# A change to a kernel

A Trainium2 kernel in Tile. Each change is traced through the code before it is run; then its result is given, and at the end why.

## The reference

~~~python
import jax, jax.numpy as jnp
from jax import lax
import numpy as np
D_MODEL = 1024
BATCH = 1
SEQ = 2048
DEPTH = 2
HEAD_DIM = 64
N_HEADS_A = D_MODEL // HEAD_DIM
WIDTH_A = N_HEADS_A * HEAD_DIM
N_Q_HEADS_B = D_MODEL // HEAD_DIM
N_KV_HEADS_B = 4
GROUP_B = N_Q_HEADS_B // N_KV_HEADS_B
WIDTH_B = N_Q_HEADS_B * HEAD_DIM
KV_WIDTH_B = N_KV_HEADS_B * HEAD_DIM
WINDOW = 128
Q_BLOCK = 128
ROT_DIM = HEAD_DIM // 4
ROPE_THETA = 500000.0
EPS = 1e-6
N_A_LAYERS = DEPTH // 2
N_B_LAYERS = DEPTH - N_A_LAYERS
kernel_name = "yoco_fox_swa_sink_hybrid"
def rmsnorm(x, g):
    xf = x.astype(jnp.float32)
    y = xf * lax.rsqrt(jnp.mean(xf * xf, axis=-1, keepdims=True) + EPS)
    return (y * g.astype(jnp.float32)).astype(x.dtype)
def partial_rope(x, positions):
    x_rot, x_pass = x[..., :ROT_DIM], x[..., ROT_DIM:]
    half = ROT_DIM // 2
    inv_freq = jnp.power(jnp.float32(ROPE_THETA), -jnp.arange(0, ROT_DIM, 2, dtype=jnp.float32) / ROT_DIM)
    ang = positions.astype(jnp.float32)[:, None] * inv_freq[None, :]
    cos = jnp.cos(ang)[None, :, None, :]
    sin = jnp.sin(ang)[None, :, None, :]
    xr = x_rot.astype(jnp.float32)
    x1, x2 = xr[..., :half], xr[..., half:]
    rot = jnp.concatenate([x1 * cos - x2 * sin, x1 * sin + x2 * cos], axis=-1)
    return jnp.concatenate([rot.astype(x.dtype), x_pass], axis=-1)
def fox_attention(q, k, v, log_f):
    b, s, h, d = q.shape
    nb = s // Q_BLOCK
    scale = HEAD_DIM ** -0.5
    c = jnp.cumsum(log_f, axis=1)
    c_k = jnp.transpose(c, (0, 2, 1))
    q_blocks = jnp.moveaxis(q.reshape(b, nb, Q_BLOCK, h, d), 1, 0)
    c_blocks = jnp.moveaxis(c_k.reshape(b, h, nb, Q_BLOCK), 2, 0)
    k_pos = jnp.arange(s)
    def block(args):
        idx, qi, ci = args
        logits = jnp.einsum('bqhd,bkhd->bhqk', qi, k, preferred_element_type=jnp.float32) * scale
        logits = logits + ci[..., :, None] - c_k[..., None, :]
        q_pos = idx * Q_BLOCK + jnp.arange(Q_BLOCK)
        causal = k_pos[None, :] <= q_pos[:, None]
        logits = jnp.where(causal, logits, -jnp.inf)
        p = jax.nn.softmax(logits, axis=-1)
        return jnp.einsum('bhqk,bkhd->bqhd', p.astype(v.dtype), v)
    out = lax.map(block, (jnp.arange(nb), q_blocks, c_blocks))
    return jnp.moveaxis(out, 0, 1).reshape(b, s, h, d)
def swa_sink_attention(q, k, v, sinks):
    b, s, hq, d = q.shape
    hkv = k.shape[2]
    g = hq // hkv
    nb = s // WINDOW
    scale = HEAD_DIM ** -0.5
    qb = q.reshape(b, nb, WINDOW, hkv, g, d)
    pad = ((0, 0), (WINDOW, 0), (0, 0), (0, 0))
    kb = jnp.pad(k, pad).reshape(b, nb + 1, WINDOW, hkv, d)
    vb = jnp.pad(v, pad).reshape(b, nb + 1, WINDOW, hkv, d)
    k_band = jnp.concatenate([kb[:, :-1], kb[:, 1:]], axis=2)
    v_band = jnp.concatenate([vb[:, :-1], vb[:, 1:]], axis=2)
    logits = jnp.einsum('bnqhgd,bnkhd->bnhgqk', qb, k_band, preferred_element_type=jnp.float32) * scale
    diff = (jnp.arange(WINDOW)[:, None] + WINDOW) - jnp.arange(2 * WINDOW)[None, :]
    in_window = (diff >= 0) & (diff < WINDOW)
    k_abs = jnp.arange(nb)[:, None] * WINDOW + jnp.arange(2 * WINDOW)[None, :] - WINDOW
    valid = in_window[None] & (k_abs >= 0)[:, None, :]
    logits = jnp.where(valid[None, :, None, None], logits, -jnp.inf)
    sink = jnp.broadcast_to(sinks.astype(jnp.float32).reshape(1, 1, hkv, g, 1, 1), logits.shape[:-1] + (1,))
    probs = jax.nn.softmax(jnp.concatenate([logits, sink], axis=-1), axis=-1)[..., :-1]
    out = jnp.einsum('bnhgqk,bnkhd->bnqhgd', probs.astype(v.dtype), v_band)
    return out.reshape(b, s, hq, d)
def setup_inputs(seed: int = 0) -> dict:
    key = jax.random.key(seed)
    ks = jax.random.split(key, 20)
    f32 = jnp.float32
    in_a = 3 * WIDTH_A + N_HEADS_A + WIDTH_A
    in_b = WIDTH_B + WIDTH_B
    return {
        "x": jax.random.normal(ks[0], (BATCH, SEQ, D_MODEL), f32),
        "positions": jnp.arange(SEQ, dtype=jnp.int32),
        "norm_a_g": 1.0 + 0.02 * jax.random.normal(ks[1], (N_A_LAYERS, D_MODEL), f32),
        "w_in_a": jax.random.normal(ks[2], (N_A_LAYERS, D_MODEL, in_a), f32) * D_MODEL ** -0.5,
        "b_forget": 3.0 + 0.1 * jax.random.normal(ks[3], (N_A_LAYERS, N_HEADS_A), f32),
        "qnorm_a_g": 1.0 + 0.02 * jax.random.normal(ks[4], (N_A_LAYERS, HEAD_DIM), f32),
        "knorm_a_g": 1.0 + 0.02 * jax.random.normal(ks[5], (N_A_LAYERS, HEAD_DIM), f32),
        "w_out_a": jax.random.normal(ks[6], (N_A_LAYERS, WIDTH_A, D_MODEL), f32) * WIDTH_A ** -0.5,
        "kv_norm_g": 1.0 + 0.02 * jax.random.normal(ks[7], (D_MODEL,), f32),
        "w_kv": jax.random.normal(ks[8], (D_MODEL, 2 * KV_WIDTH_B), f32) * D_MODEL ** -0.5,
        "knorm_b_g": 1.0 + 0.02 * jax.random.normal(ks[9], (HEAD_DIM,), f32),
        "norm_b_g": 1.0 + 0.02 * jax.random.normal(ks[10], (N_B_LAYERS, D_MODEL), f32),
        "w_in_b": jax.random.normal(ks[11], (N_B_LAYERS, D_MODEL, in_b), f32) * D_MODEL ** -0.5,
        "qnorm_b_g": 1.0 + 0.02 * jax.random.normal(ks[12], (N_B_LAYERS, HEAD_DIM), f32),
        "sinks": 0.5 * jax.random.normal(ks[13], (N_B_LAYERS, N_Q_HEADS_B), f32),
        "w_out_b": jax.random.normal(ks[14], (N_B_LAYERS, WIDTH_B, D_MODEL), f32) * WIDTH_B ** -0.5,
    }
def reference(x, positions, norm_a_g, w_in_a, b_forget, qnorm_a_g, knorm_a_g, w_out_a,
              kv_norm_g, w_kv, knorm_b_g, norm_b_g, w_in_b, qnorm_b_g, sinks, w_out_b):
    b, s, _ = x.shape
    h = x
    k_shared = None
    v_shared = None
    for layer in range(DEPTH):
        if layer < N_A_LAYERS:
            i = layer
            u = rmsnorm(h, norm_a_g[i])
            proj = u @ w_in_a[i]
            q, k, v, f_logit, gate = jnp.split(
                proj, [WIDTH_A, 2 * WIDTH_A, 3 * WIDTH_A, 3 * WIDTH_A + N_HEADS_A], axis=-1)
            q = rmsnorm(q.reshape(b, s, N_HEADS_A, HEAD_DIM), qnorm_a_g[i])
            k = rmsnorm(k.reshape(b, s, N_HEADS_A, HEAD_DIM), knorm_a_g[i])
            v = v.reshape(b, s, N_HEADS_A, HEAD_DIM)
            log_f = jax.nn.log_sigmoid((f_logit + b_forget[i]).astype(jnp.float32))
            o = fox_attention(q, k, v, log_f).reshape(b, s, WIDTH_A)
            h = h + (o * jax.nn.silu(gate)) @ w_out_a[i]
        else:
            if layer == N_A_LAYERS:
                u_kv = rmsnorm(h, kv_norm_g)
                k_s, v_s = jnp.split(u_kv @ w_kv, [KV_WIDTH_B], axis=-1)
                k_shared = partial_rope(rmsnorm(k_s.reshape(b, s, N_KV_HEADS_B, HEAD_DIM), knorm_b_g), positions)
                v_shared = v_s.reshape(b, s, N_KV_HEADS_B, HEAD_DIM)
            j = layer - N_A_LAYERS
            u = rmsnorm(h, norm_b_g[j])
            q, gate = jnp.split(u @ w_in_b[j], [WIDTH_B], axis=-1)
            q = partial_rope(rmsnorm(q.reshape(b, s, N_Q_HEADS_B, HEAD_DIM), qnorm_b_g[j]), positions)
            o = swa_sink_attention(q, k_shared, v_shared, sinks[j]).reshape(b, s, WIDTH_B)
            h = h + (o * jax.nn.silu(gate)) @ w_out_b[j]
    return h
_drawn_inputs = setup_inputs
def setup_inputs(seed=0):
    import zlib
    import numpy as np
    out = dict(_drawn_inputs(seed))
    spreads = {}
    factors = {'norm_a_g': 8.0,
     'b_forget': 4.541,
     'qnorm_a_g': 8.0,
     'knorm_a_g': 8.0,
     'kv_norm_g': 8.0,
     'knorm_b_g': 8.0,
     'norm_b_g': 8.0,
     'qnorm_b_g': 8.0,
     'sinks': 200.0}
    for name, (base, spread) in spreads.items():
        noise = np.random.default_rng([zlib.crc32(name.encode()), seed]).standard_normal(out[name].shape)
        drawn = base * np.exp(spread * noise) if base else spread * noise
        out[name] = __import__('jax').numpy.asarray(drawn.astype(out[name].dtype))
    for name, factor in factors.items():
        out[name] = (out[name] * factor).astype(out[name].dtype)
    return out
~~~

## The kernel

This version passes the check below. Parts that the changes do not touch are left out, as marked.

~~~python
import math
from contextlib import ExitStack
from functools import partial
from itertools import cycle
import numpy as np
import concourse.bass as bass
import concourse.tile as tile
from concourse import mybir
from concourse._compat import with_exitstack
F32 = mybir.dt.float32
F32R = mybir.dt.float32r
BF16 = mybir.dt.bfloat16
I16 = mybir.dt.int16
I32 = mybir.dt.int32
AF = mybir.ActivationFunctionType
ALU = mybir.AluOpType
AX = mybir.AxisListType
PSUM = bass.MemoryType.PSUM
DRAM = bass.MemoryType.DRAM
P = 128
S = 2048
D = 1024
NTB = S // P
NDT = D // P
H = 16
HD = 64
NKV = 4
G = H // NKV
CH = 512
NCH = S // CH
EPS = 1e-6
NEG = -1e30
ROT = 16
THETA = 500000.0
V_LAG = 3
AHEAD = 13
SUM_LAG = 5
LOAD_AT = 7
PREP_AT = (284, 298)
RAW_AT = 302
KEPT = 2 * 3 * NDT
PAIRS_LOADED = 5
PAIRS_READY = 2
KV_LOAD_AT = 1
KV_SPLIT_AT = 3
NORM_AHEAD = 2
LOADED_AHEAD = 3
QK_LAG = 1
FACTOR_AT = 7
ROW_AT = 2
JOBS_AT = (0, 3, 6, 9)
MAX_AT = 5
EARLY = 24
REST_AT = 3
VECTORS_AT = 8
ANGLES_AT = 11
FORGET_AT = (1, 5, 8, 9, 10, 11)
T_LAG_B = 3
V_LAG_B = 4
O_LAG_B = 8
B_AHEAD = 8
B_LOAD_AT = 6
B_SPLIT_AT = 4
FEED_1 = 0
FEED_2 = 6
SLOTS = dict(big=8, st=4, wr=2, wh=9, wl=9, sq=2, qn=2, rows=1, rot=1, ro1=1, ro2=2)
BANKS = dict(b2=3, pa=1, pb=1)
BANKS_B = dict(b2=2, fl=1, pa=2, pb=1)
BANKS_ATT = dict(sc=3, mx=1, pa=1, pb=1, ac=1)
def r_(ap):
    return ap.bitcast(F32R)
def f_(ap):
    return ap.bitcast(F32)
class Pairs:
    def __init__(self, trunk, w):
        self.t, self.w = trunk, w
        self.tiles, self.raws, self.W, self.Y = {}, {}, {}, {}
        self.loaded = self.ready = 0
    def load(self, s, tags=("wh", "wl", "wh", "wl")):
        self.tiles[s] = [self.t.sb(tag, [P, CH]) for tag in tags]
        self.t.gated_load(s // NDT, s % NDT, self.tiles[s])
        self.loaded = s + 1
    def prepare(self, s):
        if s % 4 == 0:
            self.Y[s // 4] = self.t.sb("big", [P, 4, 2, CH], F32R)
        self.t.gated(self.y(s), self.tiles.pop(s))
        self.ready = s + 1
    def y(self, s):
        return self.Y[s // 4][:, s % 4]
    def weight_load(self, p, to=None):
        self.raws[p] = self.t.sb("st", [P, D]) if to is None else to
        self.t.nc.sync.dma_start(out=self.raws[p], in_=self.w[p * P : (p + 1) * P, :])
    def weight_split(self, p):
        nc = self.t.nc
        if p % 2 == 0:
            both = self.t.sb("big", [P, 2, 2, D], F32R)
            self.W[p], self.W[p + 1] = both[:, 0], both[:, 1]
        h, lo = (self.W[p][:, k] for k in range(2))
        raw = self.raws.pop(p)
        nc.scalar.copy(h, raw)
        nc.vector.tensor_tensor(lo, raw, f_(h), ALU.subtract)
    def step(self, s):
        while self.loaded < min(s + PAIRS_LOADED + 1, NCH * NDT):
            self.load(self.loaded)
        if self.ready < min(s + PAIRS_READY + 1, NCH * NDT):
            self.prepare(self.ready)
        if s + PAIRS_READY < NDT:
            self.weight_split(s + PAIRS_READY)
        if s + NDT // 2 < NDT:
            self.weight_load(s + NDT // 2)
class Trunk:
    def __init__(self, ctx, tc, a, out):
        self.ctx, self.tc, self.nc, self.a, self.out = ctx, tc, tc.nc, a, out
        dr = ctx.enter_context(tc.tile_pool(name="dram", bufs=1, space=DRAM))
        self.d = {
            name: dr.tile(shape, F32, name=name, tag=name)
# ... lines 117 to 135 left out
        self.const = ctx.enter_context(tc.tile_pool(name="const", bufs=1))
        self.mem = ctx.enter_context(tc.tile_pool(name="mem", bufs=1))
# ... lines 138 to 140 left out
    def sb(self, tag, shape, dt=F32, bufs=None):
        return self.mem.tile(shape, dt, name=tag, tag=tag, bufs=bufs or SLOTS[tag])
    def psum(self, banks):
        if self.acc_open is not None:
            self.acc_open.__exit__(None, None, None)
            self.acc_open = None
        if banks is not None:
            self.banks = banks
            self.acc_open = self.tc.tile_pool(
                name="acc", bufs=1, space=PSUM, reuse_waits="tile"
            )
            self.acc = self.acc_open.__enter__()
    def ps(self, tag, shape):
        return self.acc.tile(shape, F32, name=tag, tag=tag, bufs=self.banks[tag])
    def constants(self):
        nc, cp, a = self.nc, self.const, self.a
        def select(view, src, pattern, base, cm, fill):
            nc.gpsimd.affine_select(
                out=view, in_=src, pattern=pattern, compare_op=ALU.is_ge,
                fill=fill, base=base, channel_multiplier=cm,
            )
        def tile_(name, shape, dt=F32):
            return cp.tile(shape, dt, name=name, tag=name)
        self.ones = tile_("ones", [P, P])
        nc.gpsimd.memset(self.ones, 1.0)
        self.tri = tile_("tri", [P, P])
        select(self.tri, self.ones, [[1, P]], 0, -1, 0.0)
        self.ident = tile_("ident", [P, P])
        select(self.ident, self.tri, [[-1, P]], 0, 1, 0.0)
        self.fold = tile_("fold", [P, 32])
        nc.vector.tensor_tensor(self.fold, self.ident[:, :32], self.ident[:, 32:64], ALU.add)
        for c in (64, 96):
            nc.vector.tensor_tensor(self.fold, self.fold, self.ident[:, c : c + 32], ALU.add)
        nc.vector.tensor_single_scalar(self.fold, self.fold, 2.0, ALU.mult)
        self.identb = tile_("identb", [P, P], BF16)
        nc.vector.tensor_copy(self.identb, self.ident)
        self.mask_s = tile_("mask_s", [P, 2, P], BF16)
        nc.gpsimd.memset(self.mask_s, 0.0)
        for i in range(2):
            select(self.mask_s[:, i], self.mask_s[:, i], [[1, P]], 0, -1, NEG)
        self.band = tile_("band", [P, 2, P], BF16)
        nc.gpsimd.memset(self.band[:, 0], 0.0)
        select(self.band[:, 0, :], self.band[:, 0, :], [[-1, P]], 0, 1, NEG)
        nc.vector.tensor_tensor(self.band[:, 1], self.tri, self.ident, ALU.subtract)
        self.loads = []
        warm = tile_("warm", [P, 1])
        nc.scalar.activation(warm, self.ones[:, :1], AF.Sqrt)
        def vector(name, n, views):
            t = tile_(name, [P, n])
            for rows, src in views:
                self.loads.append((t[rows], src))
            return t
        def column(name, src, n):
            return vector(name, n, [(slice(0, P), src.rearrange("(t p) -> p t", p=P))])
        def pair_column(name, src):
            col = src.rearrange("(p o) -> p o", o=1)
            return vector(name, 1, [(slice(0, HD), col), (slice(HD, P), col)])
        def row(name, src, n):
            return vector(name, n, [(slice(0, P), src.to_broadcast([P, n]))])
        self.g_a = column("g_a", a["norm_a_g"][0], NDT)
        self.bf = row("bf", a["b_forget"], H)
# ... lines 202 to 209 left out
    def load_vectors(self, loads):
        for t, src in loads:
            self.tc.keep_in_program_order(
                self.nc.sync.dma_start(out=t, in_=src, allow_slow_non_contiguous=True)
            )
    def vectors(self):
        nc = self.nc
        self.load_vectors(self.loads[1:])
        for t in (self.g_qb, self.g_kb):
            for s in range(2):
                nc.vector.memset(t[s * HD : s * HD + ROT, :], 1.0)
        nc.vector.tensor_single_scalar(self.g_qb, self.g_qb, HD**-0.5, ALU.mult)
    def angles(self):
# ... lines 223 to 231 left out
        pf = self.sb("qn", [P, NTB])
# ... lines 233 to 249 left out
        cst = self.const.tile([P, 2, NTB, 8], F32, name="cossin", tag="cossin")
        cs, sn = cst[:, 0], cst[:, 1]
# ... lines 252 to 257 left out
        self.cs, self.sn = cs, sn
    def rotary(self, g):
        nc = self.nc
        t = self.sb("rot", [P, 2, NTB, ROT])
        C, T = t[:, 0], t[:, 1]
        def gb(lo):
            return g[:, lo : lo + 8].unsqueeze(1).to_broadcast([P, NTB, 8])
        nc.vector.tensor_tensor(C[:, :, :8], self.cs, gb(0), ALU.mult)
        nc.vector.tensor_tensor(C[:, :, 8:], self.cs, gb(8), ALU.mult)
        nc.vector.scalar_tensor_tensor(T[:, :, :8], self.sn, -1.0, gb(8), ALU.mult, ALU.mult)
        nc.vector.tensor_tensor(T[:, :, 8:], self.sn, gb(0), ALU.mult)
        return C, T
    def flip(self, out, in_):
        return self.nc.tensor.transpose(out, in_, self.ident)
    def rstd(self, sm, n, count, ss=None, out=None):
        nc = self.nc
        ss_, v, r, t = (sm[:, i, :n] for i in range(4))
        ss = ss_ if ss is None else ss
        nc.vector.tensor_scalar(v, ss, 1.0 / count, EPS, ALU.mult, ALU.add)
        nc.scalar.activation(t, v, AF.Sqrt)
        nc.vector.reciprocal(r, t)
        nc.vector.tensor_tensor(t, r, r, ALU.mult)
        nc.vector.scalar_tensor_tensor(t, t, -0.5, v, ALU.mult, ALU.mult)
        out = r if out is None else out
        nc.vector.scalar_tensor_tensor(out, t, 1.5, r, ALU.add, ALU.mult)
        return out
    def load_block(self, src, tb):
        xt = self.sb("wr" if tb % 2 and tb < NTB - 4 else "st", [P, D])
        if len(src.shape) == 4:
            self.nc.sync.dma_start(out=xt.rearrange("p (c t) -> p c t", t=P), in_=src[tb])
        else:
            self.nc.sync.dma_start(out=xt, in_=src[tb * P : (tb + 1) * P, :])
        return xt
    def split_block(self, xt, turned, uh, ul):
        nc = self.nc
        if turned:
            u = xt.rearrange("p (c t) -> p c t", t=P)
        else:
            u = self.ps("b2", [P, NDT, P])
            for dt in range(NDT):
                self.flip(u[:, dt, :], xt[:, dt * P : (dt + 1) * P])
        nc.scalar.copy(uh, u)
        nc.vector.tensor_tensor(ul, u, f_(uh), ALU.subtract)
    def block_squares(self, xt):
        nc = self.nc
        nc.scalar.activation(xt, xt, AF.Square)
        sums = self.sb("ro2", [P, P])
        nc.vector.tensor_reduce(sums, xt.rearrange("p (c t) -> p t c", t=P), AX.X, ALU.add)
        return sums
    def block_sums(self, both, tb):
        nc = self.nc
        ps = self.ps("pa", [P, 2])
        for i, sums in enumerate(both):
            self.tc.keep_in_program_order(
                nc.tensor.matmul(
                    ps[:, i : i + 1], sums, self.ones[:, :1], start=True, stop=True
                )
            )
        return ps
    def rstd_row(self, r, i):
        nc = self.nc
        ps = self.ps("pa", [NTB, P])
        self.tc.keep_in_program_order(self.flip(ps, r))
        row = self.sb("ro1", [NTB, P])
        nc.vector.tensor_single_scalar(row, ps, 0.5 if i else 1.0, ALU.mult)
        nc.sync.dma_start(out=self.d["rr"][i].rearrange("(b t) -> b t", t=P), in_=row)
# ... lines 324 to 359 left out
    def weights_ahead(self, src, g, hs, ls):
        raws = {}
        for i in range(KV_SPLIT_AT - KV_LOAD_AT + NDT // 2):
# ... lines 363 to 376 left out
            yield
    def split_weight(self, h, lo, raw, gain):
        nc = self.nc
        return (
            nc.scalar.activation(h, raw, AF.Copy, scale=gain),
            nc.vector.scalar_tensor_tensor(lo, raw, gain, f_(h), ALU.mult, ALU.subtract),
        )
    def qk_norm(self, ps, nh, tb, rope, r0):
# ... lines 385 to 394 left out
        if rope is not None:
            C, T = rope
            t1, t2 = self.sb("ro1", [P, nh, ROT]), self.sb("ro2", [P, nh, ROT])
            def bc(tab, lo, n):
                return tab[:, tb, lo : lo + n].unsqueeze(1).to_broadcast([P, nh, n])
            nc.vector.tensor_tensor(t1, qn[:, :, :ROT], bc(C, 0, ROT), ALU.mult)
# ... lines 401 to 404 left out
    def qk_transpose(self, qn, nh, gain, stage, t0, tag):
        nc = self.nc
        np_ = nh // 2
        tps = self.ps(tag, [P, np_, P])
        qf = qn.rearrange("p h d -> p (h d)")
        for j in range(np_):
            self.flip(tps[:, j, :], qf[:, j * P : (j + 1) * P])
        hv, lv = (s[:, :, t0 : t0 + P] for s in stage)
        nc.scalar.activation(r_(hv), tps, AF.Copy, scale=gain)
        nc.vector.scalar_tensor_tensor(r_(lv), tps, gain, hv, ALU.mult, ALU.subtract)
    def qk_store(self, stage, dst, p0, np_, t0, w, hi_first):
        view = dst.rearrange("(p s) r t -> s r p t", s=2)
        for which, t in enumerate(stage):
            r0 = 0 if hi_first == (which == 0) else HD
            for s in range(2):
                self.nc.sync.dma_start(
                    out=view[s, r0 : r0 + HD, p0 : p0 + np_, t0 : t0 + w],
                    in_=t[s * HD : (s + 1) * HD],
                )
    def v_tile(self, ps, nh, dst, r0):
        nc = self.nc
        st = self.sb("sq" if nh <= 4 else "st", [P, nh, P])
        pv = ps.rearrange("p (h d) -> p h d", d=HD)
        nc.scalar.activation(r_(st[:, :, :HD]), pv, AF.Copy, scale=r0)
        nc.vector.scalar_tensor_tensor(
            r_(st[:, :, HD:]), pv, r0, st[:, :, :HD], ALU.mult, ALU.subtract
        )
        nc.sync.dma_start(out=dst, in_=st)
    def factor_rows(self, i, ch):
        rows = self.sb("rows", [P, CH])
        self.nc.sync.dma_start(
            out=rows,
            in_=self.d["rr"][i : i + 1, ch * CH : (ch + 1) * CH].to_broadcast([P, CH]),
        )
        return rows
    def to_row(self, m, row):
        nc = self.nc
        for j in range(4):
            nc.sync.dma_start(
                out=f_(row[:, j * P : (j + 1) * P]), in_=f_(m[:, j : j + 1]),
                allow_slow_non_contiguous=True,
            )
# ... lines 447 to 451 left out
        def parts(tb):
            ch, t0 = divmod(tb * P, CH)
            if ch not in uh:
                uh[ch] = self.sb("big", [P, NDT, CH], F32R)
                ul[ch] = self.sb("big", [P, NDT, CH], F32R)
            return (u[ch][:, :, t0 : t0 + P] for u in (uh, ul))
        def load(tb):
            blocks[tb] = xt = self.load_block(src, tb)
            if not turned:
                _, junk = parts(tb)
                if tb % 2 == 0:
                    small[tb] = self.sb("sm", [P, 4, 8], bufs=4)
                ss = small[tb // 2 * 2][:, 0, tb % 2 : tb % 2 + 1]
                nc.scalar.activation(
                    junk, xt.rearrange("p (c t) -> p c t", t=P), AF.Square, accum_out=ss
                )
        def fetch(n, loads=()):
            while done[0] < min(n, NTB):
                load(done[0])
                done[0] += 1
                for other in loads:
                    other()
                loads = ()
        def upto(n, loads=()):
            while done[1] < min(n, NTB):
                fetch(done[1] + LOADED_AHEAD, loads)
                loads = ()
                tb = done[1]
                self.split_block(blocks[tb], turned, *parts(tb))
                done[1] += 1
        def factor(tb, dt):
            both = (tb, tb + 1)
            if tb % 2:
                return
            if turned and dt == 0:
                for b in both:
                    blocks[b] = self.block_squares(blocks[b])
            if dt == FACTOR_AT:
                sm = self.sb("sm", [P, 4, 8], bufs=4) if turned else small[tb]
                ss = self.block_sums([blocks[b] for b in both], tb) if turned else None
                self.rstd(sm, 2, D, ss=ss, out=factors[:, tb : tb + 2])
        return upto, factor, uh, ul, factors, fetch
    def projections(self, normed, groups, row, later=None, pre=None, hook=None, first=None):
# ... lines 495 to 499 left out
            def load_raw(dt):
                g0 = groups[0]
                nc.sync.dma_start(
                    out=raw0[:, dt : dt + 2, :],
                    in_=g0["w"][dt * P : (dt + 2) * P, g0["c0"] : g0["c0"] + CH].rearrange(
                        "(k p) c -> p k c", p=P
                    ),
                )
# ... lines 508 to 514 left out
        SW = 2 * P
        stages = {}
        z, forget = None, []
        def finish(q, qn, tb):
            t0 = (tb * P) % SW
            np_ = q["nh"] // 2
            if t0 == 0:
                stages[0] = tuple(self.sb("st", [P, np_, SW]) for _ in range(2))
            self.qk_transpose(qn, q["nh"], q["gain"], stages[0], t0, ("pa", "pb")[tb % 2])
            if t0 + P == SW:
                self.qk_store(
                    stages[0], q["dst"], q["p0"], np_, tb * P - t0, SW, q["hi_first"]
                )
# ... lines 528 to 530 left out
            def spill_u(ch, k, c0):
                t = (uh, ul)[k]
                c = slice(c0, c0 + NDT // 2)
                tc.keep_in_program_order(
                    nc.sync.dma_start(
                        out=spill[ch, k, c].rearrange("c p t -> p c t"), in_=f_(t[ch][:, c])
                    )
                )
            def split_w(dt):
                g = gain[:, dt : dt + 1]
                raw, hi, lo = (self.sb("st", [P, D]) for _ in range(3))
                nc.sync.dma_start(out=raw, in_=wg[dt * P : (dt + 1) * P, cg : cg + D])
                nc.scalar.activation(r_(hi), raw, AF.Copy, scale=g)
                nc.vector.scalar_tensor_tensor(r_(lo), raw, g, hi, ALU.mult, ALU.subtract)
                for k, t in enumerate((hi, lo)):
                    nc.sync.dma_start(
                        out=wsplit[:, :, dt // 2, k, dt % 2, :].rearrange("f p x -> p f x"),
                        in_=t.rearrange("p (f x) -> p f x", x=P),
                    )
# ... lines 550 to 554 left out
        for gi, grp in enumerate(groups):
            x2 = grp.get("extra")
            n = grp["n"] + (x2[1] if x2 else 0)
            if gi or first is None:
                W = self.weights(
                    grp["w"], grp["c0"], grp["n"], grp["gain"], x2, ahead=None if gi else raw0
                )
            else:
                W = first
# ... lines 564 to 643 left out
    def forget(self, z):
# ... lines 645 to 649 left out
        def logs():
            self.log_sigmoid(z, e, u, d, r)
        def running():
            both = self.ps("b2", [P, 2, NTB, H])
            inb, tot = both[:, 0], both[:, 1]
            for o, m in ((inb, self.tri), (tot, self.ones)):
                self.tc.keep_in_program_order(
                    nc.tensor.matmul(
                        o.rearrange("p t h -> p (t h)"), m, flat, start=True, stop=True
                    )
                )
            nc.vector.memset(e[:, 0, :], 0.0)
            for tb in range(1, NTB):
                nc.vector.tensor_tensor(e[:, tb, :], tot[:, tb - 1, :], e[:, tb - 1, :], ALU.add)
            nc.vector.tensor_tensor(z, inb, e, ALU.add)
        def rows(ch):
            sc = -float(HD) ** 0.5
            tr = self.ps(("pa", "pb")[ch % 2], [H, 4, P])
            for j in range(4):
                self.tc.keep_in_program_order(self.flip(tr[:, j, :], z[:, ch * 4 + j, :]))
            trf = tr.rearrange("h j t -> h (j t)")
            hl = self.sb("wr", [H, 2, CH])
            nc.scalar.activation(r_(hl[:, 0, :]), trf, AF.Copy, scale=sc)
            nc.vector.scalar_tensor_tensor(
                r_(hl[:, 1, :]), trf, sc, hl[:, 0, :], ALU.mult, ALU.subtract
            )
            nc.sync.dma_start(
                out=self.d["ca"][:, :, ch * CH : (ch + 1) * CH].rearrange("k h t -> h k t"),
                in_=hl,
            )
        return [logs, running] + [partial(rows, ch) for ch in range(NCH)]
    def log_sigmoid(self, z, e, u, d, r):
        nc = self.nc
        nc.vector.tensor_single_scalar(e, z, -1.0, ALU.mult)
        nc.vector.tensor_tensor(e, e, z, ALU.min)
        nc.scalar.activation(e, e, AF.Exp)
        nc.vector.tensor_single_scalar(u, e, 1.0, ALU.add)
        nc.vector.scalar_tensor_tensor(d, u, -1.0, e, ALU.add, ALU.subtract)
        nc.vector.reciprocal(r, u)
        nc.vector.tensor_tensor(d, d, r, ALU.mult)
        nc.scalar.activation(u, u, AF.Ln)
        nc.vector.tensor_tensor(u, u, d, ALU.subtract)
        nc.vector.scalar_tensor_tensor(r, z, 0.0, u, ALU.min, ALU.subtract)
    def attention_a(self, op):
        nc, tc, d = self.nc, self.tc, self.d
        kbt, qbt = self.sb("big", [P, 2, S], F32R), self.sb("big", [P, 2, S], F32R)
        for i in range(2):
            nc.gpsimd.memset(f_(kbt[64:67, i, :]), -1.0)
            nc.gpsimd.memset(f_(qbt[64:67, i, :]), 1.0)
        mask_m = self.sb("rot", [P, 1024], BF16)
        nc.gpsimd.memset(mask_m, 0.0)
        nc.gpsimd.affine_select(
            out=mask_m[:, -P:], in_=mask_m[:, -P:], pattern=[[-1, P]], compare_op=ALU.is_ge,
            fill=NEG, base=0, channel_multiplier=1,
        )
        NSB = CH // 32
        part = self.sb("part", [P, 2, NCH, NSB], bufs=1)
        roots = self.sb("ro1", [NCH * NSB, 2, 32])
        heads, state = {}, {}
        units = [(h, ch) for h in range(H) for ch in range(NCH)]
        steps = [(u, p) for u, (h, ch) in enumerate(units) for p in range(2 * ch + 2)]
        per_head = len(steps) // H
        def load_max(h):
            kb, qb = kbt[:67, h % 2, :], qbt[:67, h % 2, :]
            heads[h] = [None, kb, None, qb, None, None]
            nc.sync.dma_start(out=f_(kb[:HD, :]), in_=d["ka"][h, HD:, :])
            nc.sync.dma_start(out=f_(kb[64:66, :]), in_=d["ca"][:, h, :])
            nc.sync.dma_start(out=f_(qb[:HD, :]), in_=d["qa"][h, :HD, :])
        def load_rest(h):
            kq = self.sb("big", [P, 2, S], F32R)
            nc.sync.dma_start(out=f_(kq[:, 0, :]), in_=d["ka"][h])
            nc.sync.dma_start(out=f_(kq[:, 1, :]), in_=d["qa"][h])
            if h % 2 == 0:
                v2 = self.sb("big", [P, 2, NTB, P], F32R)
            else:
                v2 = heads[h - 1][5]
            v = v2[:, h % 2]
            nc.sync.dma_start(out=f_(v), in_=d["va"][h].rearrange("(n p) e -> p n e", p=P))
            heads[h][0], heads[h][2] = kq[:, 0, :], kq[:, 1, :]
            heads[h][4:] = v, v2
        def sums(u):
            h, ch = units[u]
            nc.vector.tensor_reduce(
                part[:, h % 2, ch, :], state[u][0].rearrange("p (b i) -> p b i", i=32),
                AX.X, ALU.add, apply_transpose=True,
            )
        def recips(h, c0=0, c1=NCH):
            nr = (c1 - c0) * NSB
            ps = self.ps("sc", [nr, 32])
# ... lines 739 to 748 left out
        def max_pieces(h, ch):
# ... lines 750 to 752 left out
            def piece(j, part):
                if "m" not in tiles:
                    tiles["m"] = self.sb("m", [P, 4], F32R, bufs=3)
                    if parts == 2:
                        tiles["mt"] = self.sb("mt", [P, 4, 2], bufs=2)
                m, mt = tiles["m"], tiles.get("mt")
                i = ch * 4 + j
                w = (i + 1) * P // parts
# ... lines 761 to 764 left out
                for b in range(nb):
                    mm = nc.tensor.matmul(
                        ps[:, b, :wb], qb[:66, i * P : (i + 1) * P],
                        kb[:66, k0 + b * wb : k0 + (b + 1) * wb],
                        start=True, stop=True,
                    )
                    if "mx" not in self.banks:
                        self.tc.keep_in_program_order(mm)
                o = m[:, j : j + 1] if parts == 1 else mt[:, j, part : part + 1]
                lg = ps[:, :nb, :wb]
                if part == parts - 1:
                    mask = mask_m[:, 1024 - w :].rearrange("p (b k) -> p b k", b=nb)
                    nc.vector.tensor_tensor_reduce(
                        out=lg, in0=lg, in1=mask, scale=1.0, scalar=NEG,
                        op0=ALU.add, op1=ALU.max, accum_out=f_(o),
                    )
                else:
                    nc.vector.reduce_max(o, lg, axis=AX.XY)
                if j == 3 and part == parts - 1:
                    if parts == 2:
                        nc.vector.reduce_max(m, mt, axis=AX.X)
                    self.to_row(m, qb[66:67, ch * CH : (ch + 1) * CH])
            return [partial(piece, j, part) for j in range(4) for part in range(parts)]
        def blocks(ch, p):
            if p < 2 * ch:
                return [(2 * p, 0, 512, 0), (2 * p + 1, 0, 512, 512)]
            if p == 2 * ch:
                return [(2 * p, 0, 512, 0), (2 * p + 1, 128, 384, 512)]
            return [(2 * p, 256, 256, 0), (2 * p + 1, 384, 128, 256)]
        def scores(n, u, p):
            h, ch = units[u]
            ka, kb, qa, qb, v, _ = heads[h]
            bl = blocks(ch, p)
            diag, last = p >= 2 * ch, p > 2 * ch
            tiles = [self.ps("sc", [P, CH]) for _ in range(1 if last else 2)]
            tw = bl[1][3] + bl[1][2]
            pf = self.sb("st", [P, 1024])
            ph, pl = pht[:, n % 4, :], plt[:, n % 4, :]
            for n_, (k, q0, w, off) in enumerate(bl):
                qs = slice(ch * CH + q0, ch * CH + q0 + w)
                ks = slice(k * P, (k + 1) * P)
                ps = tiles[0 if last else n_]
                o0 = off if last else 0
                o = ps[:, o0 : o0 + w]
                nc.tensor.matmul(o, ka[:, ks], qa[:, qs], start=not (last and n_), stop=False)
                nc.tensor.matmul(o, kb[:, ks], qb[:, qs], start=False, stop=not diag)
            if last:
                o = tiles[0].rearrange("p (b q) -> p b q", b=2)[:, :, :P]
                nc.tensor.matmul(o, self.identb, self.mask_s, start=False, stop=True)
                nc.scalar.activation(pf[:, :tw], tiles[0][:, :tw], AF.Exp, scale=HD**-0.5)
            else:
                for n_, ps in enumerate(tiles if diag else ()):
                    mm = nc.tensor.matmul(
                        ps[:, :P], self.identb, self.mask_s[:, 0], start=False, stop=True
                    )
                    if n_:
                        tc.keep_in_program_order(mm)
                for ps, (k, q0, w, off) in zip(tiles, bl):
                    nc.scalar.activation(
                        pf[:, off : off + w], ps[:, :w], AF.Exp, scale=HD**-0.5
                    )
            nc.scalar.copy(ph[:, :tw], pf[:, :tw])
            nc.gpsimd.tensor_tensor(pl[:, :tw], pf[:, :tw], f_(ph[:, :tw]), ALU.subtract)
            if p == 0:
                state[u] = [self.ps("ac", [P, CH]), None]
                nc.scalar.copy(state[u][0], pf[:, :CH])
            acc = state[u][0]
            for n_, (k, q0, w, off) in enumerate(bl):
                if p == 0 and n_ == 0:
                    continue
                a_ = acc[:, q0 : q0 + w]
                nc.vector.tensor_tensor(a_, a_, pf[:, off : off + w], ALU.add)
            if last:
                sums(u)
            return (u, p, ph, pl)
        def values(item):
            u, p, ph, pl = item
            h, ch = units[u]
            v = heads[h][4]
            if p == 0:
                state[u][1] = self.ps("pa", [P, CH])
            pv = state[u][1]
            last = p == 2 * ch + 1
            for n_, (k, q0, w, off) in enumerate(blocks(ch, p)):
                for i, src in enumerate((ph, pl)):
                    nc.tensor.matmul(
                        pv[:, q0 : q0 + w], v[:, k, :], src[:, off : off + w],
                        start=(p == 0 and n_ == 0 and i == 0),
                        stop=(last and n_ == 1 and i == 1),
                    )
            if last:
                state.pop(u)
                ov = self.sb("sq", [P, CH])
                nc.scalar.copy(ov, pv)
                rows, cols = slice(h * HD, (h + 1) * HD), slice(ch * CH, (ch + 1) * CH)
                nc.sync.dma_start(out=d["om"][rows, cols], in_=ov[:HD, :])
                nc.sync.dma_start(out=d["oc"][rows, cols], in_=ov[HD:, :])
        def gate():
            for ch in range(NCH):
                rows, us = self.factor_rows(0, ch), []
                for dt in range(NDT):
                    us.append([self.sb(t, [P, CH], F32R) for t in ("wh", "wl")])
# ... lines 867 to 895 left out
        def more_pieces(n):
            nonlocal loaded
            while len(pieces) < n and loaded < H:
                load_max(loaded)
                if loaded:
                    load_rest(loaded)
                for ch in range(NCH):
                    pieces.extend(max_pieces(loaded, ch))
                loaded += 1
# ... lines 905 to 910 left out
        def ahead(target):
            nonlocal done
            while done < min(target, len(pieces)):
                pieces[done]()
                done += 1
# ... lines 916 to 922 left out
        filler, fed, total = gate(), 0, NCH * NDT * NDT * 3
        gate_bank, weight_slots, rest = "pb", cycle(["wr"]), False
        def feed(n, pause=False):
            nonlocal fed, rest
            if pause and rest:
                rest = False
                return
            while fed < min(total, n):
                next(filler, None)
                fed += 1
                if pause and fed % (3 * NDT) == 0:
                    rest = True
                    break
# ... lines 936 to 971 left out
        for _ in filler:
            pass
    def gated_load(self, ch, p, tiles):
        nc, d = self.nc, self.d
        rows, cols = slice(p * P, (p + 1) * P), slice(ch * CH, (ch + 1) * CH)
# ... lines 977 to 980 left out
        for s in range(2):
# ... lines 982 to 985 left out
            )
    def gated(self, y, tiles):
        nc = self.nc
        m, c, g, rb = tiles
        yh, yl = (y[:, k] for k in range(2))
        nc.gpsimd.tensor_tensor(m, m, c, ALU.add)
        nc.vector.tensor_tensor(m, m, rb, ALU.mult)
        nc.vector.tensor_tensor(m, m, g, ALU.mult)
        nc.scalar.copy(yh, m)
        nc.vector.tensor_tensor(yl, m, f_(yh), ALU.subtract)
    def out_a(self, op, res, dst, ahead, fetch, norm):
        nc = self.nc
        xr = None
# ... lines 999 to 1037 left out
    def attention_b(self, w_out, res, dst):
        nc, d = self.nc, self.d
        units = [(i, g) for i in range(NTB) for g in range(NKV)]
        N = len(units)
        blk, st, dvs, operands = {}, {}, {}, {}
        def load(i):
            k0 = max(i - 1, 0) * P
            w = (i + 1) * P - k0
            ts_ = slice(i * P, (i + 1) * P)
            if i < 2:
                operands[i] = self.sb("big", [P, 4 * 1024], F32R)
            t = operands[i % 2]
            qa = t[:, : H * P].rearrange("p (h q) -> p h q", q=P)
            ka = t[:, H * P : H * P + NKV * 256].rearrange("p (g k) -> p g k", k=256)
            k2 = t[:, H * P + NKV * 256 :].rearrange("p (g k) -> p g k", k=256)
            kd = d["kb"][:, :, k0 : k0 + w]
            nc.sync.dma_start(out=f_(qa), in_=d["qb"][:, :, ts_].rearrange("h r t -> r h t"))
            nc.sync.dma_start(out=f_(ka[:, :, :w]), in_=kd.rearrange("g r t -> r g t"))
            if i < 2:
                nc.gpsimd.memset(f_(k2[:HD]), 0.0)
            nc.sync.dma_start(
                out=f_(k2[HD:, :, :w]), in_=kd[:, :HD, :].rearrange("g r t -> r g t")
            )
            blk[i] = [ka, k2, qa, None, None, w]
        def load_v(i):
            ts_ = slice(i * P, (i + 1) * P)
            v = self.sb(("qn", "qn", "rows")[i % 3], [P, NKV, P], F32R)
            nc.sync.dma_start(
                out=f_(v), in_=d["vb"][:, ts_, :].rearrange("g t e -> t g e")
            )
            g = yg[:, 2 + i % 2, :].rearrange("p (c t) -> p c t", t=P)
            nc.sync.dma_start(out=g, in_=d["gtb"][:, ts_].rearrange("(c p) t -> p c t", p=P))
            blk[i][3:5] = v, g
# ... lines 1071 to 1098 left out
        def norm_weights(u):
            pf, rs = st[u]
            self.tc.keep_in_program_order(nc.vector.reciprocal(rs, rs))
            nc.gpsimd.tensor_tensor(
                pf, pf, rs.unsqueeze(2).to_broadcast([P, G, P]), ALU.mult
            )
            st[u] = pf
# ... lines 1106 to 1122 left out
        def differences(i):
            v, before = f_(blk[i][3]), f_(blk[i - 1][3])
            t = self.sb("wl", [P, NKV, P])
            nc.gpsimd.tensor_tensor(t, v, before, ALU.subtract)
            t_ = t[:, :, :HD]
            nc.gpsimd.tensor_tensor(t_, t_, t[:, :, HD:], ALU.add)
            dv = self.sb("wh", [P, NKV, P], F32R)
            nc.scalar.copy(dv[:, :, :HD], t_)
            nc.gpsimd.tensor_tensor(dv[:, :, HD:], t_, f_(dv[:, :, :HD]), ALU.subtract)
            dvs[i] = dv
        def values(u):
# ... lines 1134 to 1142 left out
            for n_, (v, src) in enumerate(terms):
                nc.tensor.matmul(
                    pv.rearrange("p h q -> p (h q)"), v[:, g, :],
                    src.rearrange("p h q -> p (h q)"),
                    start=n_ == 0, stop=n_ == len(terms) - 1,
                )
            cr = self.sb("wr", [HD, G, P])
            nc.scalar.copy(cr, pv[HD:])
            y = pv[:, 1::2, :]
            for s in (1, 0):
                nc.vector.tensor_tensor(
                    y[s * HD : (s + 1) * HD], pv[:HD, s::2, :], cr[:, s::2, :], ALU.add
                )
            pr = slice(g * G // 2, (g + 1) * G // 2)
            nc.vector.tensor_tensor(y, y, blk[i][4][:, pr, :], ALU.mult)
            yh, yl = (yt(i, k, pr) for k in range(2))
            nc.scalar.copy(yh, y)
            nc.vector.tensor_tensor(yl, y, f_(yh), ALU.subtract)
        yg = self.sb("big", [P, 4, 1024])
        yv = yg[:, :2, :].rearrange("p k (c t) -> p k c t", t=P)
        odd, php = [], None
        def yt(i, k, pr):
            if i % 2 == 0:
                return r_(yv[:, k, pr, :])
            t = odd[k][pr.start // 4]
            return t[:, pr.start % 4 : pr.start % 4 + pr.stop - pr.start, :]
        W, raws = [[None] * 2 for _ in range(2)], {}
        def weight_load(j):
            half, t = 1 - j // 4, j % 4 * 2
            raws[j] = self.sb("wr", [P, 2, CH])
            nc.sync.dma_start(
                out=raws[j],
                in_=w_out[t * P : (t + 2) * P, half * CH : (half + 1) * CH].rearrange(
                    "(k p) c -> p k c", p=P
                ),
            )
        def weight_split(j):
            half, t = 1 - j // 4, j % 4 * 2
            if t % 4 == 0:
                W[half][t // 4] = self.sb("big", [P, 2, 4, CH], F32R)
            h, lo = (W[half][t // 4][:, k, t % 4 : t % 4 + 2, :] for k in range(2))
            raw = raws.pop(j)
            nc.scalar.copy(h, raw)
            nc.vector.tensor_tensor(lo, raw, f_(h), ALU.subtract)
        load(0)
        load_v(0)
        yield
        self.psum(BANKS_B)
        def project():
            for i in range(NTB):
                rows = slice(i * P, (i + 1) * P)
                for nh in range(2) if i else (1, 0):
                    ns = slice(nh * CH, (nh + 1) * CH)
                    xr = self.sb("sq", [P, CH])
                    nc.sync.dma_start(out=xr, in_=res[rows, ns])
                    ps = self.ps("fl" if (i, nh) == (NTB - 1, 0) else "pb", [P, CH])
                    for p in range(NDT):
                        for n_, (y, k) in enumerate(((0, 0), (0, 1), (1, 0))):
                            nc.tensor.matmul(
                                ps, yt(i, y, slice(p, p + 1))[:, 0, :],
                                W[nh][p // 4][:, k, p % 4, :],
                                start=(p == 0 and n_ == 0), stop=(p == NDT - 1 and n_ == 2),
                            )
                            if n_ == 2 and p == NDT - 1:
                                nc.vector.tensor_tensor(xr, ps, xr, ALU.add)
                                nc.sync.dma_start(out=dst[rows, ns], in_=xr)
                            yield
        filler, fed, total = project(), 0, NTB * 2 * NDT * 3
        def feed(n):
            nonlocal fed
            while fed < min(n, total):
                next(filler, None)
                fed += 1
        per = total // N
        for n in range(N + V_LAG_B):
            if n < N:
                scores(n)
            if 0 < n <= N:
                norm_weights(n - 1)
            if n == T_LAG_B:
                php = self.sb("big", [P, 2, 2, 2, G, P], F32R)
            if n == V_LAG_B + NKV:
                odd += [[self.sb(t, [P, 4, P], F32R) for _ in range(2)] for t in ("wh", "wl")]
            if 0 <= n - B_SPLIT_AT < NDT:
                weight_split(n - B_SPLIT_AT)
            if 0 <= n + 1 - B_SPLIT_AT < NDT:
# ... lines 1229 to 1239 left out
            if n < N:
                i, g = units[n]
                if g == NKV - 2 and i + 1 < NTB:
                    load(i + 1)
                if g == NKV - 1 and i + 1 < NTB:
                    load_v(i + 1)
            yield
        feed(total)
    def layer_a(self):
        a, d = self.a, self.d
        x, w = a["x"][0], a["w_in_a"][0]
        def group(c0, heads, extra=None, **parts):
            return dict(w=w, c0=c0, n=heads * HD, gain=self.g_a, extra=extra, **parts)
        def q_(h0, nh, c0=0):
            return dict(nh=nh, gain=self.g_qa, dst=d["qa"], p0=h0 // 2, hi_first=True, c0=c0)
        def k_(h0, nh):
            return dict(nh=nh, gain=self.g_ka, dst=d["ka"], p0=h0 // 2, hi_first=False, c0=0)
        def v_(h0, nh):
            return dict(c0=0, nh=nh, h0=h0, dst=d["va"])
# ... lines 1259 to 1269 left out
        def hook(tb, dt):
            if (tb, dt) == (MAX_AT, 0) or tb >= MAX_AT + 3 and dt in (1, 4, 6):
                next(steps)
# ... lines 1273 to 1281 left out
        first = [], []
# ... lines 1283 to 1285 left out
        return normed, first
    def layer_b(self, normed, first):
        a, d = self.a, self.d
        w = a["w_in_b"][0]
# ... lines 1290 to 1314 left out
        def hook(n):
            if n == B_LOAD_AT or n >= NTB - B_AHEAD:
                next(steps)
# ... lines 1318 to 1321 left out
def yoco_kernel(ctx: ExitStack, tc: tile.TileContext, a: dict, out: bass.AP):
    t = Trunk(ctx, tc, a, out)
    t.constants()
    t.layer_b(*t.layer_a())
_INS = [
# ... lines 1327 to 1329 left out
def kernel(**inputs):
# ... lines 1331 to 1336 left out
    for name in _INS + ["x_t"]:
        v = np.ascontiguousarray(inputs[name])
        arrays[f"in_{name}"] = v
        a[name] = nc.dram_tensor(
            f"in_{name}", v.shape, mybir.dt.from_np(v.dtype), kind="ExternalInput"
        ).ap()
    out = nc.dram_tensor("out_h", (1, S, D), F32, kind="ExternalOutput").ap()
# ... lines 1344 to 1348 left out
~~~

## The check

Each version is built for the chip and then run in the instruction-level simulator with its race detector on. The run must end, and the outputs must be finite and agree with the reference within bounds. A version can fail by a data race, a semaphore race, a deadlock, NaN or inf, wrong values, a read of memory that it has not written, or a refusal by the build. The simulator fills memory that was never written with NaN and refuses most reads of bytes that still belong to an earlier tile. Tile gives a tile its slot at its first write; tiles of one tag take their slots in the order in which the code first writes them, while other ready work may be reordered; a deadlock over slots is found when the kernel is built.

## Change 1, to the kernel above

~~~diff
--- before.py
+++ after.py
@@ -30,6 +30,8 @@
 NCH = S // CH
 EPS = 1e-6
 NEG = -1e30
+FAR = -(2.0**100)
+SIXTEEN = 16
 ROT = 16
 THETA = 500000.0
 V_LAG = 3
@@ -174,10 +176,6 @@
         nc.vector.tensor_single_scalar(self.fold, self.fold, 2.0, ALU.mult)
         self.identb = tile_("identb", [P, P], BF16)
         nc.vector.tensor_copy(self.identb, self.ident)
-        self.mask_s = tile_("mask_s", [P, 2, P], BF16)
-        nc.gpsimd.memset(self.mask_s, 0.0)
-        for i in range(2):
-            select(self.mask_s[:, i], self.mask_s[:, i], [[1, P]], 0, -1, NEG)
         self.band = tile_("band", [P, 2, P], BF16)
         nc.gpsimd.memset(self.band[:, 0], 0.0)
         select(self.band[:, 0, :], self.band[:, 0, :], [[-1, P]], 0, 1, NEG)
@@ -694,6 +692,17 @@
         nc, tc, d = self.nc, self.tc, self.d
         kbt, qbt = self.sb("big", [P, 2, S], F32R), self.sb("big", [P, 2, S], F32R)
         for i in range(2):
+            k_, q_ = (f_(t[:, i, :]).rearrange("p (c t) -> p c t", t=CH) for t in (kbt, qbt))
+            nc.gpsimd.memset(k_, 1.0)
+            nc.gpsimd.memset(q_, FAR)
+            for at, first, sign in ((k_, SIXTEEN, 1), (q_, 0, 1), (q_, SIXTEEN - 1, -1)):
+                nc.gpsimd.affine_select(
+                    out=r_(at), in_=at, pattern=[[0, NCH], [sign, CH]], compare_op=ALU.is_ge,
+                    fill=0.0, base=sign * (96 * SIXTEEN - first),
+                    channel_multiplier=-SIXTEEN * sign,
+                )
+            for t in (kbt, qbt):
+                nc.gpsimd.memset(f_(t[64:96, i, :]), 0.0)
             nc.gpsimd.memset(f_(kbt[64:67, i, :]), -1.0)
             nc.gpsimd.memset(f_(qbt[64:67, i, :]), 1.0)
         mask_m = self.sb("rot", [P, 1024], BF16)
@@ -795,6 +804,8 @@
             h, ch = units[u]
             ka, kb, qa, qb, v, _ = heads[h]
             bl = blocks(ch, p)
+            if p >= 2 * ch:
+                kb, qb = (t[:, h % 2, :] for t in (kbt, qbt))
             diag, last = p >= 2 * ch, p > 2 * ch
             tiles = [self.ps("sc", [P, CH]) for _ in range(1 if last else 2)]
             tw = bl[1][3] + bl[1][2]
@@ -806,23 +817,21 @@
                 ps = tiles[0 if last else n_]
                 o0 = off if last else 0
                 o = ps[:, o0 : o0 + w]
-                nc.tensor.matmul(o, ka[:, ks], qa[:, qs], start=not (last and n_), stop=False)
-                nc.tensor.matmul(o, kb[:, ks], qb[:, qs], start=False, stop=not diag)
+                nc.tensor.matmul(o, ka[:, ks], qa[:, qs], start=True, stop=False)
+                nc.tensor.matmul(o, kb[:, ks], qb[:, qs], start=False, stop=True)
             if last:
-                o = tiles[0].rearrange("p (b q) -> p b q", b=2)[:, :, :P]
-                nc.tensor.matmul(o, self.identb, self.mask_s, start=False, stop=True)
                 nc.scalar.activation(pf[:, :tw], tiles[0][:, :tw], AF.Exp, scale=HD**-0.5)
             else:
-                for n_, ps in enumerate(tiles if diag else ()):
-                    mm = nc.tensor.matmul(
-                        ps[:, :P], self.identb, self.mask_s[:, 0], start=False, stop=True
-                    )
-                    if n_:
-                        tc.keep_in_program_order(mm)
                 for ps, (k, q0, w, off) in zip(tiles, bl):
                     nc.scalar.activation(
                         pf[:, off : off + w], ps[:, :w], AF.Exp, scale=HD**-0.5
                     )
+            if diag:
+                own = pf[:, : 2 * bl[1][3]].rearrange("p (b q) -> p b q", b=2)[:, :, :P]
+                nc.gpsimd.affine_select(
+                    out=own, in_=own, pattern=[[0, 2], [1, P]], compare_op=ALU.is_ge,
+                    fill=0.0, base=0, channel_multiplier=-1,
+                )
             nc.scalar.copy(ph[:, :tw], pf[:, :tw])
             nc.gpsimd.tensor_tensor(pl[:, :tw], pf[:, :tw], f_(ph[:, :tw]), ALU.subtract)
             if p == 0:
~~~

### Trace

1. The diff, hunk by hunk.
- Constants: `FAR = -(2.0**100)` and `SIXTEEN = 16` are added.
- `constants`: `mask_s` ([P, 2, P] BF16 in the const pool), its memset and two selects are removed.
- `attention_a` set-up: for i in 0, 1 whole [128, 2048] halves of `kbt` and `qbt` (tag "big") are memset to 1.0 and FAR, cut by three `affine_select` calls each, rows 64:96 are zeroed, then rows 64:67 set to -1 and 1 as before.
- `scores`: for `p >= 2 * ch`, `kb, qb` become the full 128-row halves instead of 67 rows.
- `scores`: every score tile gets two matmuls; the second block of the last step now also has `start=True`; the mask matmuls with `identb` go; after the exponential a gpsimd `affine_select` zeroes part of `pf`.

2. What do rows 96..127 of `kbt` hold? The view `k_` is [128, NCH=4, CH=512], pattern `[[0,4],[sign,512]]`. For k: first=16, sign=1, base = 96*16-16 = 1520, channel multiplier -16. Value = 1520 + t - 16p >= 0 keeps 1.0, so t >= 16(p-96)+16 = 16(r+1), with r = p-96. Rows below 96 have the value positive: p=95 gives 0 + t >= 0, kept. So row r is 1 for keys whose offset in the chunk is at least 16(r+1). r=31 gives t >= 512, never: all zero.

3. The q side. First call: base 1536, value 1536 + t - 16p = t - 16r >= 0 kept. Second: sign=-1, base = -(1536-15) = -1521, multiplier +16: -1521 - t + 16p = 16r + 15 - t >= 0 kept. So row r is FAR for 16r <= t <= 16r+15. For rows below 96 the second fill gives 0 (p=95: -1 - t < 0). The product over rows 96..127 for query t in group r=t//16 is FAR where key t_k >= 16(r+1), that is where the key lies in a later 16-group than the query. Within one chunk, such keys are after the query. Keys of the query's own group but later than it are left for the `affine_select` on `pf`.

4. Do rows 64..95 add correctly? Rows 64:96 are zeroed and then 64:67 receive -1 or 1; later `load_max` writes `kb[64:66]` from "ca" and `kb[:HD]`, `qb[:HD]`, and `to_row` writes `qb[66:67]`. Rows 67..95 are zero on both sides. `load_max` uses `[:67]`, so rows 96+ are not overwritten. Partition starts 64 with 32 rows and full 128 are quadrant aligned. Rows 0..63 hold 1.0 or 0 from set-up until `load_max` overwrites them all (`kb[:HD, :]` and `qb[:HD, :]` over all S columns). Finite everywhere.

5. Chunk alignment: a diagonal step `p >= 2*ch` for ch has blocks 4ch..4ch+3: k = 2p = 4ch and 4ch+1 for p=2ch, and 4ch+2, 4ch+3 for p=2ch+1. Keys and queries both lie in chunk ch, so the same-chunk offset comparison is valid. Blocks: (4ch,0,512,0), (4ch+1,128,384,512), (4ch+2,256,256,0), (4ch+3,384,128,256). Off-diagonal steps use `heads[h]` 67-row slices, so no mask. Good.

6. Numbers: does FAR harm precision? Where the key is not later by group, the products are FAR*0 or 0*1 = 0 exactly; -2^100 is a power of two, exact under the float32r rounding. Where masked, the sum is -2^100 times one row (each query has exactly one row r nonzero) plus small terms; finite. Exp with scale 0.125 of about -1.6e29 goes to the low end, 0, as with -1e30 before. FAR*0 is 0 with no infinity.

7. Now unmasked future keys in the own 16-group: their logits are not bounded by the running maximum that `max_pieces` computes, since that uses the causal `mask_m`. With qnorm and knorm gains at 8 each, q and k norm about 8*8=64 each, so |logit| after scaling could reach 64*64/8 = 512 and beyond; the typical spread is q·k/8 with standard deviation 64*8/8 = 64. Can exp overflow to inf? exp(x) exceeds fp32 at x about 88.7. The row maximum for query t is subtracted; the maximum over causal keys. For query t=0 of the sequence the only causal key is 0, its logit about N(0,64). Key 1..15 logits for that query are N(0,64) too, so the difference is about N(0,90) per key: above 88 with probability around 0.16 for each of 15 keys, over 16 heads. Inf in `pf` is thus close to certain at query 0..3 of chunk 0, in some head.

8. Does the `affine_select` remove an inf? It is a select: `fill` where the compare fails, rather than a multiplication, so the slot gets 0.0. `ident` and `band` use select with NEG on finite data. But the check fails by "NaN or inf ... on the way". The question is whether an inf written to `pf` by the activation is itself a fault. Per the check, "the outputs must be finite"; "A version fails by ... NaN or inf". The mask fill happens before `ph`, `pl`, and `acc` read `pf`, so the outputs do not carry it.

9. How large is it after the forgetting term? `ca` adds -c scaled: c_q - c_k for a later k adds c_q - c_k = -(sum of negative log f) >= 0, small as b_forget is about 13.6: near zero. So it does not help. The intended guard in the original, masking before exp by NEG, is gone for in-group keys. Query 16m positions mid-sequence have a maximum over many keys (about 3 sigma = 190), so excess over 88 is rare there; but the first chunk has it.

10. Does step 7's scale hold? `g_qa` is scaled by qnorm_a_g about 8, `g_ka` likewise; rmsnorm makes per-element unit magnitude; q·k = 64 * sum of 64 unit products, about 64*8=512 standard deviation, times 0.125 = 64. Yes. With query 0 in 16 heads and keys 1..15: 240 draws at sigma 90 with a shared own-logit, expected many above 88. An activation output of inf in `pf` occurs on every schedule. Does the printed code bound `pf` in between? `scores` shows none: activation, then select.

11. Is the select's region right? diag with p=2ch: `bl[1][3]`=512, `pf[:, :1024]` as b=2, q=512, first 128 columns each: columns 0..127 are block 4ch's queries 0..127 (own), columns 512..639 are block 4ch+1's queries 128..255 (own). For last: `bl[1][3]`=256, `pf[:, :512]` with b=2,q=256: columns 0..127 and 256..383, own blocks; tw = 256+128 = 384, allocated 1024, in bounds. Pattern [[0,2],[1,P]], multiplier -1: q - k >= 0 kept. Right. `rearrange` on an F32 slice, SBUF, legal for gpsimd.

12. Bank rules: for the last step both groups share one bank with `start=True` twice. Order: block 0 matmuls (start, then accumulate) finish before block 1's start. The Trainium skill's PSUM page says the second `first_mm` clears the bits but not the data, and the first group is closed by then provided TensorE keeps program order; the group's four matmuls all write `tiles[0]`. Could Tile reorder block 1's start between block 0's two? Same bank, tracked as one tile with different columns: 0:256 and 256:384. Tile's ready-work reordering could in principle interleave if dependencies are by region. The earlier code avoided it with `start=not (last and n_)`, and uses `keep_in_program_order` elsewhere for sharing (`block_sums`, `rows`), with single matmuls per group. If block 1's start came between, block 0's second matmul would overwrite. Both block operands `ka, qa, kb, qb` become ready together in the usual trip, and priority follows program order, so interleaving is improbable.

13. Race on rows 96..127: `kbt` set-up is once; the matmul reading the full 128 rows depends on the loads of rows 0..66 tracked by Tile. `load_max(h+2)` rewrites rows 0..66 of the same half, already WAR-ordered against `scores(h)`. `r_(at)` output against f32 in: same bytes, rounding producer present for rows 96+; rows 67..95 are last written by a memset through `f_`, as the passing code did for rows 64:67. Closed.

14. Weighing: masks, chunk alignment, select region and bank order hold. The one fault candidate is inf in `pf` before the select. The true exponent excess at early queries is about 90 sigma-wide, so inf arises at the ACT output on any schedule; the check counts infinities on the way as a failure. The forecast is a failure by NaN or inf, with passing possible if only consumed values matter.

Verdict before the run: it produces NaN or inf (chance of passing: 36 in 100).

### Result

The version produced NaN or inf.

~~~text
NonfiniteError: dt.float32@sc_5673_set:[[512, 128], [1, 512]]_acted has 4 nonfinite elements, 0.006103515625%
~~~

## Trying a fix

Steps 7 and 10 found it: 4 nonfinite values in a 128 by 512 `sc` activation are `AF.Exp` overflowing on later keys of a query's own 16-group. Those scores need a bound before the exponential; clamping own blocks at 64.0 keeps `mask_s` gone and the select.

~~~diff
--- before.py
+++ after.py
@@ -820,4 +820,8 @@
                 nc.tensor.matmul(o, ka[:, ks], qa[:, qs], start=True, stop=False)
                 nc.tensor.matmul(o, kb[:, ks], qb[:, qs], start=False, stop=True)
+            if diag:
+                for ps in tiles:
+                    o = ps.rearrange("p (b q) -> p b q", q=bl[1][3])[:, :, :P]
+                    nc.vector.tensor_single_scalar(o, o, 64.0, ALU.min)
             if last:
                 nc.scalar.activation(pf[:, :tw], tiles[0][:, :tw], AF.Exp, scale=HD**-0.5)
~~~

Causal scores have their row maximum subtracted, so they stay near or below zero and the clamp leaves them alone; a later key gives at most exp(8), which the select zeroes. The views cover columns 0..127, and 256..383 in the last step, all written. No slot is added. The remaining risk is the second `start=True` in the last step's bank. Chance of passing: 83 in 100.

The patched version passed the check.

The run confirms the cure: the clamp bounds the scores before `AF.Exp`, and causal scores survive it (the patched version was not run on a chip). It gives up none of the change, but adds a Vector pass per score tile between matmuls and exponential on diagonal steps. That causal scores stay near or below zero leans on `max_pieces`, partly left out. The second `start=True` in the last step's bank passed here without any added order.

## Why change 1 failed

The deciding rule comes from the message: a nonfinite activation result fails at once, even where a later select removes it. Before the change, the `self.identb` matmuls added NEG from `mask_s` to every later key before `AF.Exp`.

On a chip, the code fills those positions with 0.0 before `ph`, `pl` and `acc` read `pf`, so only the checker objects to this event; not run.

The trace in hindsight. The forecast was right, for the right cause: step 7, with step 10 repeating it.

Step 1, "three `affine_select` calls each": per i, `kbt` gets one and `qbt` two. Its "every score tile gets two matmuls" is wrong for the last step, where one tile holds two blocks and gets four. Step 13, "rewrites rows 0..66": `load_max` writes `kb` rows 0..65 and `qb` rows 0..63; `to_row` writes `qb` row 66.

Step 8 quotes "on the way" from the check, and step 14 repeats the idea, but the printed check does not contain those words. Step 8 also says `ident` uses the select with NEG: its fill is 0.0, and of the two only `band` is filled with NEG.

Step 12's "improbable" was a guess about scheduling: the patched version keeps the second `start=True` and passed, which shows that the order of this build was harmless. Steps 7 and 9 leaned on `max_pieces`, partly left out, though the `mask_m` lines are printed.

To carry over. When a mask is moved from before an exponential to after it, check that the exponential stays finite at every position still unmasked, through the maximum subtracted or through another bound such as the clamp; here that maximum covered causal keys only.
